# A change to a kernel

A Trainium2 kernel in raw Bass. Each change is traced through the code before it is run; then its result is given, and at the end why.

## The inputs

From the reference program:

~~~python
D_MODEL = 1024
BATCH = 1
SEQ = 512
DEPTH = 2
DEC_BATCH = 8
DEC_SEQ = 1
PAST_LEN = 4096
PAGE_SIZE = 128
D_MIX = D_MODEL
POOL_WIDTH = D_MIX // 4
POOL_WINDOWS = (2, 4, 8, 16)
POOL_GROUPS = len(POOL_WINDOWS)
POOL_GROUP_DIM = POOL_WIDTH // POOL_GROUPS
POOL_STATE = max(POOL_WINDOWS) - 1
MLSTM_WIDTH = D_MIX // 2
MLSTM_HEADS = 4
MLSTM_HEAD_DIM = MLSTM_WIDTH // MLSTM_HEADS
MLSTM_CHUNK = 128
GMLP_WIDTH = D_MIX // 4
GMLP_GROUPS = 4
GMLP_GROUP_DIM = GMLP_WIDTH // GMLP_GROUPS
GMLP_CHUNK = 128
D_IN = POOL_WIDTH + 4 * MLSTM_WIDTH + 2 * MLSTM_HEADS + 2 * GMLP_WIDTH
D_FF = 2816
N_EXPERTS = 8
TOP_K = 2
D_FF_EXPERT = 1408
PLE_DIM = 256
N_DENSE = (DEPTH + 1) // 2
N_MOE = DEPTH // 2
RMS_EPS = 1e-6
kernel_name = "hybrid_pool_mlstm_gmlp_decoder_step"
~~~

The reference program's inputs, by name, type and shape:

~~~text
x_prompt: float32 [1, 512, 1024]
x_sample: float32 [8, 1, 1024]
state_pool: float32 [2, 8, 15, 256]
state_mlstm_C: float32 [2, 8, 4, 128, 128]
state_mlstm_n: float32 [2, 8, 4, 128]
state_mlstm_m: float32 [2, 8, 4]
p_prompt: float32 [2, 1, 512, 256]
p_sample: float32 [2, 8, 1, 256]
norm_mix_pre: float32 [2, 1024]
norm_mix_post: float32 [2, 1024]
norm_ffn_pre: float32 [2, 1024]
norm_ffn_post: float32 [2, 1024]
norm_ple: float32 [2, 1024]
w_in: float32 [2, 1024, 2824]
pool_w: float32 [2, 4, 64, 64]
pool_scale: float32 [2, 256]
mlstm_b_i: float32 [2, 4]
mlstm_b_f: float32 [2, 4]
mlstm_norm_w: float32 [2, 512]
gmlp_norm_w: float32 [2, 256]
gmlp_ws: float32 [2, 4, 128, 128]
gmlp_bs: float32 [2, 4, 128]
w_out: float32 [2, 1024, 1024]
ffn_w_gate: float32 [1, 1024, 2816]
ffn_w_up: float32 [1, 1024, 2816]
ffn_w_down: float32 [1, 2816, 1024]
moe_router_w: float32 [1, 1024, 8]
moe_router_b: float32 [1, 8]
moe_w_gate: float32 [1, 8, 1024, 1408]
moe_w_up: float32 [1, 8, 1024, 1408]
moe_w_down: float32 [1, 8, 1408, 1024]
ple_w_gate: float32 [2, 1024, 1024]
ple_w_proj: float32 [2, 256, 1024]
~~~

## The kernel

This version passes the check below. Parts that the changes do not touch are left out, as marked.

~~~python
import concourse.bass as bass
from concourse import mybir
from contextlib import ExitStack
f32 = mybir.dt.float32
f32r = mybir.dt.float32r
u32 = mybir.dt.uint32
ACT = mybir.ActivationFunctionType
ALU = mybir.AluOpType
AXX = mybir.AxisListType.X
P = 128
DEPTH, DM, SEQ, NB = 2, 1024, 512, 8
TOK = SEQ + NB
HALF = TOK // 2
DC = DM // P
TT = SEQ // P
# ... lines 16 to 69 left out
def build(nc, A, O):
    ctx = ExitStack()
    with ctx:
        def sb(name, shape, dt=f32):
            return ctx.enter_context(nc.sbuf_tensor(name, shape, dt))
        def sem(name):
            return ctx.enter_context(nc.semaphore(name))
        x = sb("x", [P, DC, TOK])
        with nc.sbuf_tensor("hx_lo_b", [P, 2, DM], f32r) as hx_lo_b, nc.sbuf_tensor("in0r", [P, 5 * CAP + HALF - CAP], f32r) as in0r:
            pass
        with nc.sbuf_tensor("under_xg", [P, DC, TOK], f32), nc.sbuf_tensor("xg_hi", [P, DC, P], f32r) as xg_hi, \
                nc.sbuf_tensor("xg_lo", [P, DC, P], f32r) as xg_lo:
            pass
        with nc.sbuf_tensor("under_put7", [P, 17, TOK], f32), nc.sbuf_tensor("put7", [P, TOK], f32r) as put7, \
                nc.sbuf_tensor("put7x", [P, TOK], f32r) as put7x:
# ... lines 85 to 110 left out
        with nc.sbuf_tensor("h_hi", [P, DC, TOK], f32r) as h_hi, \
                nc.sbuf_tensor("h_lo", [P, DC, TOK], f32r) as h_lo:
            pass
        with nc.sbuf_tensor("y_hi", [P, DC, TOK], f32r) as y_hi, \
                nc.sbuf_tensor("y_lo", [P, DC, TOK], f32r) as y_lo:
            pass
        with nc.sbuf_tensor("htok", [P, 5, DM], f32) as htok:
            pass
        with nc.sbuf_tensor("rows_raw", [P, 5, DM], f32), nc.sbuf_tensor("hx_lo_a", [P, 3, DM], f32r) as hx_lo_a:
            pass
        ra = sb("region_a", [P, 2 * DC * TOK])
        with nc.sbuf_tensor("gu", [P, FCH, TOK], f32) as gu:
            pass
        with nc.sbuf_tensor("dw", [P, 6, DM], f32r) as dw, nc.sbuf_tensor("ring_more", [P, RING - 8, DM], f32) as ring_more:
            pass
        with nc.sbuf_tensor("rows", [H, 6, TOK], f32) as rows:
            pass
        with nc.sbuf_tensor("gu_hi", [P, FCH, TOK], f32r) as gu_hi, \
                nc.sbuf_tensor("gu_lo", [P, FCH, TOK], f32r) as gu_lo:
            pass
        with nc.sbuf_tensor("hx_hi", [P, 5, DM], f32r) as hx_hi:
# ... lines 132 to 135 left out
        with nc.sbuf_tensor("p_hi", [P, 2, TOK], f32r) as p_hi, \
                nc.sbuf_tensor("p_lo", [P, 2, TOK], f32r) as p_lo:
            pass
        rc = sb("region_c", [P, 2, 2, EXT])
        with nc.sbuf_tensor("wlo", [P, 4, KMAX * P], f32r) as wlo, nc.sbuf_tensor("whi", [P, 4, KMAX * P], f32r) as whi:
# ... lines 141 to 146 left out
        with nc.sbuf_tensor("ys1", [P, DM], f32) as ys1:
            pass
        with nc.sbuf_tensor("yhl", [P, 2, 2, P], f32r) as yhl, nc.sbuf_tensor("yxhl", [P, 2, 2, P], f32r) as yxhl:
# ... lines 150 to 176 left out
        rt_col = sb("rt_col", [P, 5])
# ... lines 178 to 275 left out
        def hx_lo(t):
            return hx_lo_a[:, t] if t < 3 else hx_lo_b[:, t - 3]
        def first_at(k):
            return (lin if k < 4 else aux)[:, k % 4, 0:CAP]
        def first_wide(k):
            return (lin if k < 4 else aux)[:, k % 4, 0:HALF]
        def xg_at(k):
            return aux[:, 2 if k >= 6 else 3, k % 3 * CAP:(k % 3 + 1) * CAP]
        def main_bank(b, r):
            return lin[:, 2 * (b % 2) + r]
# ... lines 286 to 310 left out
        lin = ctx.enter_context(nc.psum_tensor("lin", [P, 4, 512], f32))
        aux = ctx.enter_context(nc.psum_tensor("aux", [P, 4, 512], f32))
# ... lines 313 to 332 left out
            sem(s) for s in ("g_sq", "g_mean", "g_r", "g_ms_then_vn", "g_t", "g_ev", "g_mix", "g_y"))
        acol_t, acol_ok = sem("acol_t"), sem("acol_ok")
        st_k, st_den, st_d, st_num, st_mean, st_in, st_r, st_y = (
            sem(s) for s in ("st_k", "st_den", "st_d", "st_num", "st_mean", "st_in", "st_r", "st_y"))
        C_in = [sem("C_in0"), sem("C_in1")]
        C_st = sem("C_st")
        kq_ev, kq_st, k_in, q_in, cn_ready, cq_done = (
            sem(s) for s in ("kq_ev", "kq_st", "k_in", "q_in", "cn_ready", "cq_done"))
        kv_t, kv_ev, g_st, g_in, e_ready, e_mask, s_ready = (
            sem(s) for s in ("kv_t", "kv_ev", "g_st", "g_in", "e_ready", "e_mask", "s_ready"))
        nd_ready, nd_den, sq_then_rms, ms_ok, h_row, kw_ready, c_ready, c_ev, c_out = (
            sem(s) for s in ("nd_ready", "nd_den", "sq_then_rms", "ms_ok", "h_row", "kw_ready", "c_ready", "c_ev", "c_out"))
        hm, hr, hy2 = (sem(s) for s in ("hm", "hr", "hy2"))
# ... lines 346 to 353 stand in the diff
        xg_act, xg_dve, ys_act, ys_dve = sem("xg_act"), sem("xg_dve"), sem("ys_act"), sem("ys_dve")
        all_free, all_silu, all_gu = [sem("all_free0"), sem("all_free1")], sem("all_silu"), sem("all_gu")
        yx_t, y_stored, cb_b, cb_t, cb_acc = (
            sem(s) for s in ("yx_t", "y_stored", "cb_b", "cb_t", "cb_acc"))
        y_back = [sem(f"y_back{n}") for n in range(4)]
        moe_mm = sem("moe_mm")
        put_t, put_ok, oh_t, oh_acc = (sem(s) for s in ("put_t", "put_ok", "oh_t", "oh_acc"))
        rt_lg, rt_e, rt_gate, gb_mm, gb_ok, dw_hi, dw_lo = (
            sem(s) for s in ("rt_lg", "rt_e", "rt_gate", "gb_mm", "gb_ok", "dw_hi", "dw_lo"))
        out_st, y_st = sem("out_st"), sem("y_st")
        pp_mm, pp_ev = sem("pp_mm"), sem("pp_ev")
        ctx.enter_context(nc.allow_non_contiguous_dma(reason="per-head rows and state columns are a few words each"))
        block = ctx.enter_context(nc.Block())
# ... lines 367 to 471 left out
        def _(pool):
# ... lines 473 to 494 left out
            pool.memset(rt_col[:, :], 0.0)
# ... lines 496 to 499 left out
            for L in range(DEPTH):
# ... lines 501 to 533 left out
                def window(g):
# ... lines 535 to 551 left out
                    pool.tensor_tensor(gsq[lo:lo + 64, j, 0:SEQ], gsq[lo:lo + 64, j, 0:SEQ], zz, ALU.subtract).then_inc(pool_win, 1)
# ... lines 553 to 600 left out
                if L == 0:
# ... lines 602 to 605 left out
                    for n in range(NSLOT // P):
                        pool.dma_start(xflat[:, n].rearrange("p (a c) -> p a c", c=P), zeros).then_inc(x_zero, 16)
# ... lines 608 to 613 left out
                if L:
                    pool.wait_ge(rt_idx, 2)
                    pool.wait_ge(x_zero, 16 * (NSLOT // P))
                    for t in range(5):
                        n = P if t < TT else NB
                        pool.wait_ge(htok_ok, 5 + t + 1)
                        for k in range(2):
                            pool.indirect_dma_start(out=xslot[:, :], out_offset=bass.IndirectOffsetOnAxis(ap=idxu[0:n, t, k:k + 1], axis=0),
                                                    in_=htok[0:n, t, :], in_offset=None, bounds_check=NSLOT - 1,
                                                    oob_is_err=False).then_inc(xs_scat, 16)
                    pool.wait_ge(xs_scat, 16 * 10)
                    def load_slots(at):
                        pool.dma_start(xs[:, 0, :], xslot[at:at + P, :]).then_inc(xs_in, 16)
                        pool.dma_start(xs[0:CAP2, 1, :], xslot[at + P:at + CAP, :]).then_inc(xs_in, 16)
                    for e in range(NE):
                        pool.wait_ge(xg_t, e * DC + DC)
# ... lines 630 to 639 left out
                    pool.wait_ge(rt_idx, 3)
# ... lines 641 to 655 left out
        def _(pe):
            def mm(out, lhsT, rhs, start=True, stop=True):
                return nc.tensor.matmul(out, lhsT, rhs, start=start, stop=stop)
# ... lines 659 to 677 left out
            def spread(N):
# ... lines 679 to 682 left out
                last.then_inc(rn_t, 1)
# ... lines 684 to 719 left out
            def slab(q, par, s, kc, rhs_hi, rhs_lo, order=None, ready=None, out=None, frees=False):
# ... lines 721 to 723 left out
                if out is None:
                    out = lin[:, 2 * s:2 * s + 2]
# ... lines 726 to 741 left out
            def both(N, q, means):
# ... lines 743 to 745 left out
                for k in range(DC):
                    for s in range(2):
                        by_hi(N, q, s, k, lin[:, 2 * s:2 * s + 2])
                    if k:
                        for s in range(2):
                            by_lo(N, q, s, k - 1, lin[:, 2 * s:2 * s + 2])
                    two_means(means, k)
                for s in range(2):
                    by_lo(N, q, s, DC - 1, lin[:, 2 * s:2 * s + 2])
# ... lines 755 to 776 left out
            def project_p(L, n):
                q, s, b = ple_base(L), n // 4, n % 2
                w = 2 * (q % 2) + s
                if n % 4 == 0:
                    pe.wait_ge(lo_done, q * 2 + s + 1)
                if n < 2:
                    pe.wait_ge(pair_free[b], q)
                    pe.wait_ge(p_ok, 2 * L + 3)
                else:
                    pe.wait_ge(pp_ev, 6 * L + n - 1)
                for k in range(2):
                    at = slice((2 * (n % 4) + k) * P, (2 * (n % 4) + k + 1) * P)
                    for a in range(2):
                        o = lin[:, 2 * b + a, 0:HALF]
                        mm(o, whi[:, w, at], two(p_hi[:, k])[:, a], k == 0, False)
                        mm(o, whi[:, w, at], two(p_lo[:, k])[:, a], False, False)
# ... lines 793 to 798 stand in the diff
                    for i in range(TT):
                        nc.tensor.transpose(aux[:, 2, i * H:(i + 1) * H], rows[:, R_A, i * P:(i + 1) * P], ident[0:H, 0:H])
                    for i in range(TT):
                        nc.tensor.transpose(aux[:, 2, (TT + i) * H:(TT + i + 1) * H], rows[:, R_EM, i * P:(i + 1) * P], ident[0:H, 0:H])
                    mm(aux[:, 2, 2 * TT * H:2 * TT * H + 3 * H * NB], const[0:H, C_ONE:C_ONE + 1].to_broadcast([H, P]),
                       rows[:, R_F, 0:3 * H * NB]).then_inc(acol_t, 1)
                h = head_of(n, 8)
                if h is not None:
                    hn = H * L + h
                    pe.wait_ge(c_ev, hn + 1)
                    pe.wait_ge(h_row, hn + 1)
                    for t in range(TT):
                        last = nc.tensor.transpose(aux[:, 0, t * P:(t + 1) * P], z[:, Z_K + 3 * h, t * P:(t + 1) * P], ident)
                    last.then_inc(hm, 1)
# ... lines 813 to 889 left out
            for L in range(DEPTH):
# ... lines 891 to 897 left out
                def first_two(q):
# ... lines 899 to 905 left out
                    for s, k in steps:
# ... lines 907 to 918 left out
                        chunk_of_slab(q, s, k, lin[:, 2 * s:2 * s + 2])
                if L == 0:
                    pe.wait_ge(p_ok, 1)
                    for n in range(WARM):
                        mm(aux[:, 2 + n % 2, 0:HALF], p_hi[:, 0, 0:P], p_hi[:, 0, 0:HALF])
                for n in range(2 * WIN_P):
                    q = win_base(L) + n // 2
                    if n == 0:
                        first_two(q)
                    if n >= 2:
                        slab(q, q % 2, n % 2, DC, h_hi, h_lo, frees=n == 2 * WIN_P - 1)
                    mixers(L, n)
                stream(wout_base(L), WOUT_P, kcs("wout"), (yy, yy), order=Y_ORDER,
                       ready=lambda k: pe.wait_ge(y_ok, Y_PARTS * L + Y_ORDER.index(k) + 1))
                mean_of_sum(5 * L + 1)
# ... lines 934 to 939 stand in the diff
                        if c:
                            mean_by_tiles(5 * L + 2, c - 1)
                        if c >= 4:
                            pe.wait_ge(hx_ok, c - 3)
                        for t in range(TT):
                            last = nc.tensor.transpose(lin[:, c % 4, t * P:(t + 1) * P], x[:, c, t * P:(t + 1) * P], ident)
                        last.then_inc(hx_t, 1)
                    mean_by_tiles(5 * L + 2, DC - 1)
                    pe.wait_ge(rt_oh, 1)
                    for bank, src in ((0, glog), (1, rn_by_tile)):
                        nc.tensor.transpose(aux[:, bank, 0:P], src[:, 0:P], ident)
                        nc.tensor.transpose(aux[0:NB, bank, P:P + 32], src[0:32, P:P + NB], ident[0:32, 0:32]).then_inc(rt_lg, 1)
                    for c in range(DC):
                        if c % 4 == 0:
# ... lines 954 to 959 stand in the diff
                    for u in range(1, 6):
# ... lines 961 to 971 stand in the diff
                                        pe.wait_ge(htok_ok, t + 1)
                                    if k == 0 and part == 1:
                                        pe.wait_ge(in0_ok, t + 2)
                                    rows = hx_lo(t) if part else hx_hi[:, t]
                                    last = mm(first_wide(k), rows[0:n, k * P:(k + 1) * P], in0r[0:n, t * CAP:t * CAP + HALF], part == 0 and t == 0, part == 1 and t == 4)
                                if part:
                                    last.then_inc(xg_t, 1)
                            if part == 0:
                                last.then_inc(hx_t, 1)
                    def slots_in(e, ks):
                        for k in ks:
                            nc.tensor.transpose(xg_at(k)[:, 0:P], xs[:, 0, k * P:(k + 1) * P], ident)
                        for k in ks:
                            last = nc.tensor.transpose(xg_at(k)[:, P:CAP], xs[0:CAP2, 1, k * P:(k + 1) * P], ident[0:CAP2, 0:CAP2])
                        last.then_inc(xg_t, len(ks))
# ... lines 987 to 994 left out
                    def places():
                        pe.wait_ge(in0_ok, 7)
# ... lines 997 to 1080 left out
                    def down(e):
                        for ks in ((0, 1, 2, 3), (4, 5, 6, 7), (8, 9, 10)):
# ... lines 1083 to 1104 left out
                            if ks[0] == 0:
                                act_turned(e, 2)
                                pe.wait_ge(xs_in, (e + 1) * 32)
# ... lines 1108 to 1114 left out
                    def down_last(d, ks):
# ... lines 1116 to 1120 left out
                        for k in ks:
                            if k % 4 == 0:
                                pe.wait_ge(gu_ok, GU0 + 3 * (NE - 1) + k // 4 + 1)
                            last = mm(lin[:, (d + 2) % 4, 0:CAP], ring(n)[:, k * P:(k + 1) * P], gs[:, k], k == 0, k == FCH - 1)
# ... lines 1125 to 1160 left out
                    def experts_by_all():
# ... lines 1162 to 1172 left out
                        def gate_and_up(e):
# ... lines 1174 to 1177 left out
                            for b, wide in enumerate(BLOCKS):
# ... lines 1179 to 1181 left out
                                for c in range(wide):
                                    for r in range(2):
                                        pe.wait_ge(all_free[r], e * (FCH + DC // 2) + (4 * b + c + 1))
                                        for k in range(DC):
                                            w = ring(b * DC + k)[:, (r * wide + c) * P:(r * wide + c + 1) * P]
                                            for a in range(2):
                                                last = mm(lin[:, 2 * r + a, 0:HALF], w, two(hn(k))[:, a], k == 0, k == DC - 1)
# ... lines 1189 to 1200 left out
                        with pe.Fori(0, NE - 1) as e:
# ... lines 1202 to 1204 left out
                            for d in range(DC):
                                pe.wait_ge(all_free[d % 2], e * (FCH + DC // 2) + (FCH + d // 2 + 1))
                                for k in range(FCH):
                                    for a in range(2):
                                        last = mm(lin[:, 2 * (d % 2) + a, 0:HALF], down_slab(k, d),
# ... lines 1210 to 1214 left out
                        for d in range(DC):
                            n = GU_SLABS + d
                            pe.wait_ge(moe_in[n % RING], (NE - 1) * (16 * E_SLABS // RING) + 16 * 3)
                            pe.wait_ge(all_free[d % 2], (NE - 1) * (FCH + DC // 2) + (FCH + d // 2 + 1))
                            for k in range(FCH):
                                for a in range(2):
                                    last = mm(lin[:, 2 * (d % 2) + a, 0:HALF], ring(n)[:, k * P:(k + 1) * P], two(gu[:, k])[:, a], k == 0, k == FCH - 1)
                            last.then_inc(moe_done, 1)
                            nc.tensor.transpose(aux[0:NE, 0, 0:NE], ident[0:NE, 0:NE], ident[0:NE, 0:NE]).then_inc(yx_t, 1)
                        for e in range(NE - 1):
                            pe.wait_ge(xs_in, e * 32 + 32)
                            for k in range(DC):
                                nc.tensor.transpose(aux[0:NE, k % 2, 0:NE], ident[0:NE, 0:NE], ident[0:NE, 0:NE]).then_inc(xg_t, 1)
                        nc.tensor.transpose(aux[0:NE, 0, 0:NE], ident[0:NE, 0:NE], ident[0:NE, 0:NE]).then_inc(put_t, 1)
                        for h in range(9):
# ... lines 1230 to 1236 stand in the diff
                    with pe.If(fit == 0):
                        experts_by_all()
                    with pe.Else():
                        experts_by_slots()
                else:
                    for e in range(SLICES[0]):
                        b = ffn_base(0) + e * (GU_P + DOWN_P)
                        if e == 0:
                            pe.wait_ge(lo_done, b * 2 + 2)
                            for n in range(UNREAD):
                                mm(aux[:, 2 + n % 2, 0:HALF], whi[:, 2 * (b % 2), 0:P], two(p_hi[:, 0])[:, n % 2])
                            both(1, b, 2)
                            slab(b + 1, (b + 1) % 2, 0, DC, h_hi, h_lo, ready=spread_behind(2), out=aux[:, 2:4])
# ... lines 1250 to 1277 left out
                def two_gates():
                    q, out = ple_base(L) + 1, aux[:, 2:4]
                    pe.wait_ge(lo_done, q * 2 + 2)
                    for k in range(DC):
# ... lines 1282 to 1286 left out
                        if k >= 3:
                            chunk_of_slab(q, 1, k - 3, lin[:, 2:4])
# ... lines 1289 to 1292 left out
                    for k in range(DC - 3, DC):
                        if k == DC - 1:
                            spread(5 * L + 4)
                        chunk_of_slab(q, 1, k, lin[:, 2:4])
# ... lines 1297 to 1305 left out
        def _(act):
            def cp(out, in_, **k):
                return nc.scalar.activation(out, in_, ACT.Copy, **k)
# ... lines 1309 to 1336 left out
            def root(N):
                act.wait_ge(sq_used, (N + 1) * DC)
                if N in IN_FOUR:
                    nc.scalar.activation(rn4[:, :], aux[:, 0, 0:QUART], ACT.Ln, bias=epsc[:, :])
                    act.drain()
                    nc.scalar.activation(rn4[:, :], rn4[:, :], ACT.Exp, scale=-0.5).then_inc(sq_ready, 1)
                    act.wait_ge(rn_t, IN_FOUR.index(N) + 1)
                    cp(two(rn), aux[:, 0:2, 0:HALF]).then_inc(r_ready, 1)
                    return
                if N == 7:
# ... lines 1347 to 1349 left out
                    nc.scalar.activation(rn_by_tile[:, :], rn_by_tile[:, :], ACT.Exp, scale=-0.5).then_inc(r_ready, 1)
# ... lines 1351 to 1353 left out
                nc.scalar.activation(rn, rn, ACT.Exp, scale=-0.5).then_inc(r_ready, 1)
            def take_p(L, n):
# ... lines 1356 to 1360 left out
                cp(two(pp(L, n)), lin[:, 2 * b:2 * b + 2, 0:HALF]).then_inc(*((pair_free[b], 1) if n >= 6 else (pp_ev, 1)))
# ... lines 1362 to 1367 left out
            def new_h(N, w, ready, means=None, after=None):
                for c in range(DC):
                    ready(c)
                    cp(h_hi[:, c], x[:, c], scale=cols[:, w + c:w + c + 1]).then_inc(h_hi_ok, 1)
# ... lines 1372 to 1379 left out
            def rows_of(c):
                act.wait_ge(hx_t, c + 1)
                cp(htok[:, 0:TT, c * P:(c + 1) * P], lin[:, c % 4, :].rearrange("p (t d) -> p t d", d=P)).then_inc(hx_ok, 1)
            def round_y(k):
                cp(y_hi[:, k], z[:, y_from(k)]).then_inc(y_hi_ok, 1)
            def round_next(c):
                act.wait_ge(ple_x, c + 1)
                cp(h_hi[:, c], x[:, c], scale=cols[:, 8 + c:9 + c]).then_inc(h_hi_ok, 1)
            def rsqrt(out, in_, eps=True):
# ... lines 1389 to 1393 left out
                return nc.scalar.activation(out, out, ACT.Exp, scale=-0.5)
            def mixers(L, n):
                if n == 1:
# ... lines 1397 to 1404 left out
                    nc.scalar.activation(rows[:, R_EM], rows[:, R_EM], ACT.Exp, scale=-1.0)
                    act.drain()
                    nc.scalar.activation(rows[:, R_EM], rows[:, R_EM], ACT.Ln, bias=one[0:H]).then_inc(gate_act, 1)
                if n == 3:
                    act.wait_ge(gate_scan, L + 1)
                    nc.scalar.activation(rows[:, R_EM], rows[:, R_M], ACT.Exp, scale=-1.0)
# ... lines 1411 to 1413 left out
                    for h in range(H):
                        last = cp(rows[:, R_F, 3 * NB * h:3 * NB * (h + 1)].rearrange("p (r b) -> p r b", b=NB),
                                  rows[:, R_EM:R_A + 1, SEQ:TOK], scale=ident[0:H, h:h + 1])
# ... lines 1417 to 1422 left out
                if h is not None:
                    act.wait_ge(hm, H * L + h + 1)
                    cp(z[:, Z_Q + 3 * h, 0:SEQ], aux[:, 0, :], scale=cols[:, 84 + 4 * L + h:85 + 4 * L + h]).then_inc(hr, 1)
                h = head_of(n, 5)
                if h is not None:
# ... lines 1428 to 1435 left out
                    cp(ktok[:, :, :], aux[:, 2, :].rearrange("p (i d) -> p i d", d=P), scale=QS).then_inc(kv_ev, 1)
                    act.wait_ge(g_in, 16 * H * (L + 1))
                    if h == 0:
                        cp(gneg[:, :, :], z[:, Z_O:Z_O + H, P - 1:SEQ - P:P], scale=-1.0)
# ... lines 1440 to 1447 left out
                if h is not None:
# ... lines 1449 to 1454 left out
                    nc.scalar.activation(rms[:, :], rms[:, :], ACT.Exp, scale=-0.5).then_inc(sq_then_rms, 1)
# ... lines 1456 to 1463 left out
                if n == 18:
# ... lines 1465 to 1472 left out
                    nc.scalar.activation(gms[:, 0, :], gms[:, 0, :], ACT.Ln, scale=1.0 / 64, bias=epsc[:, :])
                    act.drain()
                    nc.scalar.activation(gms[:, :, :], gms[:, :, :], ACT.Exp, scale=-0.5).then_inc(g_r, 1)
                if n == 19:
                    act.wait_ge(pool_mm, 2 * L + 1)
                    act.wait_ge(out_st, 16 * (4 * L + 2))
                    for j in range(2):
                        last = cp(z[:, Z_POOL + j, 0:SEQ], aux[:, 3 * j, :], scale=cols[:, 80 + 2 * L + j:81 + 2 * L + j])
                    last.then_inc(pool_y, 1)
                if n == 20:
                    act.wait_ge(pool_mm, 2 * L + 2)
                    for j in range(2):
                        last = cp(z[:, Z_POOL + j, SEQ:TOK], aux[:, 3, NB * j:NB * (j + 1)], scale=cols[:, 80 + 2 * L + j:81 + 2 * L + j])
# ... lines 1486 to 1489 left out
                    nc.scalar.activation(sqS[:, :, :], sqS[:, :, :], ACT.Exp, scale=-0.5).then_inc(st_r, 1)
            for L in range(DEPTH):
# ... lines 1492 to 1495 left out
                else:
                    for c in range(DC):
                        act.wait_ge(x_in[c // 2], 16)
                        cp(h_hi[:, c], x[:, c], scale=cols[:, c:c + 1]).then_inc(h_hi_ok, 1)
# ... lines 1500 to 1507 left out
                for n in range(2 * WIN_P):
# ... lines 1509 to 1511 left out
                    if n == 2 * WIN_P - 1:
# ... lines 1513 to 1521 left out
                        nc.scalar.activation(z[:, n], z[:, n], ACT.Exp, scale=-1.0)
# ... lines 1523 to 1530 left out
                        nc.scalar.activation(z[:, n], z[:, n], ACT.Exp, scale=-1.0).then_inc(sig_o, 1)
                    elif n >= Z_O:
                        z_in(act, L, n)
                        nc.scalar.activation(z[:, n], z[:, n], ACT.Exp, scale=-1.0)
# ... lines 1535 to 1537 left out
                        nc.scalar.activation(z[:, n], z[:, n], ACT.Exp, scale=-1.0).then_inc(sig_o, 1)
# ... lines 1539 to 1543 left out
                def take_wout(s, q, i):
                    n = 2 * i + s
                    act.wait_ge(pe_slab, q * 2 + (s + 1))
                    square(5 * L + 1, n, lin[:, 2 * s:2 * s + 2, 0:HALF])
                    cp(two(acc[:, n]), lin[:, 2 * s:2 * s + 2, 0:HALF]).then_inc(pair_free[s], 1)
                    if n in P_AFTER:
                        j = P_AFTER.index(n)
                        act.wait_ge(p_in, 16 * (L + 1))
                        cp(p_hi[:, j], p_raw[:, j]).then_inc(p_hi_ok, 1)
# ... lines 1553 to 1558 left out
                act.wait_ge(m_out, 32 * (L + 1))
                act.wait_ge(out_st, 16 * 4 * (L + 1))
                act.wait_ge(c_out, 32 * H * (L + 1))
                act.wait_ge(C_st, 16 * H * (L + 1))
                if L == 0:
                    new_h(1, 32, added(0), 2)
                    root(2)
                if L:
                    cp(htok[:, TT, :].rearrange("p (a c) -> p a c", c=P), ident.rearrange("p (a c) -> p a c", a=1).to_broadcast([P, DC, P]),
                       scale=0.0)
                    for c in range(DC):
                        added(2 * L)(c)
                        square(5 * L + 2, c, two(x[:, c]))
                        if c:
# ... lines 1573 to 1584 stand in the diff
                        act.wait_ge(in0_ok, t + 2)
                        cp(htok[0:n, t, :], htok[0:n, t, :], scale=rt_col[0:n, t:t + 1]).then_inc(htok_ok, 1)
                    def square_acc7(d):
                        act.wait_ge(oh_acc, d + 1)
                        square(5 * L + 3, d, two(acc[:, d]))
                    def slot_act(e, k):
                        act.wait_ge(xg_t, e * DC + k + 1)
                        src = xg_at(k) if e else first_at(k)
                        cp(xg_hi[:, k], src[:, 0:P], scale=cols[:, 40 + k:41 + k])
                        cp(xgx[:, k], src[:, P:CAP], scale=cols[:, 40 + k:41 + k]).then_inc(xg_act, 1)
                    def round_dw(N):
                        e, n = divmod(N, E_SPLITS)
                        act.wait_ge(moe_in[n % RING], 16 * (3 * e + n // RING + 1))
                        if N >= 3:
# ... lines 1599 to 1621 left out
                    def rows7_act(d):
# ... lines 1623 to 1627 left out
                        cp(yhl[:, 0, d % 2], aux[:, 2 + d % 2, 0:P], scale=gcol[:, 0:1])
                        cp(yxhl[0:CAP2, 0, d % 2], aux[0:CAP2, 2 + d % 2, P:2 * P], scale=gcol[0:CAP2, 1:2]).then_inc(ys_act, 1)
# ... lines 1630 to 1642 left out
                    def weighted(t):
                        n = P if t < TT else NB
                        act.wait_ge(y_back[t % 4], 32 * (t // 4 + 1))
                        cp(yrow(t, 0)[0:n, :], yrow(t, 0)[0:n, :], scale=gwt[0:n, t, 0:1]).then_inc(put_ok, 1)
                    def experts_by_slots():
                        for e in range(NE):
                            for n in range(E_SPLITS if e < NE - 1 else GU_SLABS):
# ... lines 1650 to 1668 left out
                                if e == 0 and n == 6:
                                    cp(yxhl[:, :, :, :].rearrange("p r a c -> p (r a c)"), one.to_broadcast([P, 4 * P]), scale=0.0)
# ... lines 1671 to 1674 left out
                                if n == 3:
# ... lines 1676 to 1680 left out
                                    cp(put7x[:, :], one.to_broadcast([P, TOK]), scale=0.0)
# ... lines 1682 to 1689 left out
                        for d in range(DC):
# ... lines 1691 to 1701 left out
                            cp(ytb[:, 0], lin[:, (d + 2) % 4, 0:CAP]).then_inc(act_out, 1)
# ... lines 1703 to 1710 left out
                    def experts_by_all():
# ... lines 1712 to 1719 left out
                        with act.Fori(0, NE) as e:
                            act.wait_ge(gb_mm, e + 2)
                            cp(two(gb), aux[:, 2:4, 0:HALF]).then_inc(gb_ok, 1)
                            for i in range(FCH):
                                act.wait_ge(moe_mm, e * (2 * FCH) + (2 * i + 1))
                                act.wait_ge(all_gu, e * FCH + (i + 1))
                                nc.scalar.activation(two(sg), lin[:, 0:2, 0:HALF], ACT.Silu).then_inc(all_silu, 1)
# ... lines 1727 to 1740 left out
                    act.wait_ge(hx_t, DC + 2)
# ... lines 1742 to 1745 left out
                    act.wait_ge(rt_idx, 1)
# ... lines 1747 to 1815 left out
        def _(dve):
            def tt(out, a, b, op):
                return nc.vector.tensor_tensor(out, a, b, op)
            def stt(out, a, s, b, op0, op1):
                return nc.vector.scalar_tensor_tensor(out=out, in0=a, scalar=s, in1=b, op0=op0, op1=op1)
            def split(q, par, s, kc):
                slot = 2 * par + s
                dve.wait_ge(hi_done, q * 2 + (s + 1))
                tt(wlo[:, slot, 0:kc * P], wst[:, slot, 0:kc * P], whi[:, slot, 0:kc * P].bitcast(f32),
                   ALU.subtract).then_inc(lo_done, 1)
# ... lines 1826 to 1848 left out
            def low_h(N, w, c):
                dve.wait_ge(h_hi_ok, N * DC + c + 1)
                stt(h_lo[:, c], x[:, c], cols[:, w + c:w + c + 1], h_hi[:, c].bitcast(f32), ALU.mult, ALU.subtract).then_inc(h_ready, 1)
            def normed(N, w, h=None):
                for c in range(DC + 2):
                    if c < DC:
                        if N or c >= 2:
                            dve.wait_ge((x_even, x_odd)[c % 2], N * DC // 2 + c // 2)
                        stt(ut[:, c % 2], acc[:, c], cols[:, w + c:w + c + 1], rn, ALU.mult, ALU.mult).then_inc(ut_ready, 1)
# ... lines 1858 to 1864 left out
            def mixers(L, n):
# ... lines 1866 to 1871 left out
                if n == 2:
# ... lines 1873 to 1876 left out
                    stt(rows[:, R_F], rows[:, R_F], 0.0, rows[:, R_EM], ALU.min, ALU.subtract)
# ... lines 1878 to 1883 left out
                    tt(rows[:, R_A, 0:SEQ], rows[:, R_IG, 0:SEQ], rows[:, R_G, 0:SEQ], ALU.subtract)
                    dve.drain()
                    tt(rows[:, R_A, SEQ:TOK], rows[:, R_IG, SEQ:TOK], rows[:, R_M, SEQ:TOK], ALU.subtract)
                    tt(rows[:, R_G, 0:SEQ], rows[:, R_G, 0:SEQ], rows[:, R_M, 0:SEQ], ALU.subtract)
                    tt(rows[:, R_G, SEQ:TOK], tsm[:, :], rows[:, R_M, SEQ:TOK], ALU.subtract).then_inc(gate_scan, 1)
                if n == 3:
# ... lines 1890 to 1899 left out
                    for j in range(2):
                        last = stt(gsq[:, j, SEQ:TOK], gsq[:, j, SEQ:TOK], const[:, C_INVW + j:C_INVW + j + 1],
                                   z[:, Z_POOL + j, SEQ:TOK], ALU.mult, ALU.subtract)
                    last.then_inc(pool_v, 1)
                h = head_of(n, 6)
                if h is not None:
# ... lines 1906 to 1913 left out
                    stt(E[:, :, :], aux[:, 1, :].rearrange("p (i t) -> p i t", t=P), QS, E[:, :, :], ALU.mult, ALU.mult)
                    dve.wait_ge(c_ready, hn + 1)
                    nc.vector.tensor_copy(Cpre[:, 0], part_of_C(0))
                    for i in range(1, TT):
# ... lines 1918 to 1920 left out
                        last = stt(Cpre[:, i] if i < TT - 1 else Cout[:, :], Cpre[:, i - 1], since[:, i * P - 1:i * P], part_of_C(i), ALU.mult, ALU.add)
                    last.then_inc(c_ev, 1)
                    stt(kws[:, h, :], z[:, Z_K + 3 * h, SEQ:TOK], QS, dcs[:, h, 2, :], ALU.mult, ALU.mult)
                    stt(vws[:, h, :], z[:, Z_V + 3 * h, SEQ:TOK], QS, dcs[:, h, 2, :], ALU.mult, ALU.mult)
                h = head_of(n, 7)
                if h is not None:
# ... lines 1927 to 1930 left out
                    stt(pairs(dneg), pairs(den), -1.0, em_col[:, :, :, h], ALU.mult, ALU.max)
# ... lines 1932 to 1934 left out
                    stt(den[:, :], den[:, :], EPS, den[:, :], ALU.mult, ALU.mult)
# ... lines 1936 to 1938 left out
                    stt(rms[:, :], rms[:, :], 1.0 / DH, den[:, :], ALU.mult, ALU.add).then_inc(ms_ok, 1)
# ... lines 1940 to 1972 left out
                if n == 16:
                    dve.wait_ge(st_d, L + 1)
                    stt(qn[:, :, :], dS[:, :, :], -1.0, dcs[:, :, 0, :], ALU.mult, ALU.max)
# ... lines 1976 to 1985 left out
                if n == 19:
# ... lines 1987 to 1991 left out
                    for j in range(2):
                        last = stt(z[:, Z_GV + j, SEQ:TOK], z[:, Z_GV + j, SEQ:TOK], cols[:, 92 + 2 * L + j:93 + 2 * L + j],
                                   gms[:, 1, NB * j:NB * (j + 1)], ALU.mult, ALU.mult)
                    last.then_inc(g_ms_then_vn, 1)
                if n == 20:
                    dve.wait_ge(st_mean, L + 1)
                    stt(sqS[:, :, :], dS[:, :, :], EPS, aux[:, 0, 0:H * NB].rearrange("p (h b) -> p h b", b=NB),
# ... lines 1999 to 2003 left out
                    for j in range(2):
                        dve.wait_ge(g_mix, 2 * L + j + 1)
                        stt(gr[:, j, 0:SEQ].rearrange("p (i t) -> p i t", t=P), aux[:, 1 + j, :].rearrange("p (i t) -> p i t", t=P),
# ... lines 2007 to 2014 left out
                    for h in range(H):
                        last = stt(numS[:, h, :], numS[:, h, :], cols[:, 84 + 4 * L + h:85 + 4 * L + h], sqS[:, h, :], ALU.mult, ALU.mult)
            def rest_of_y(L, i):
                k = Y_ORDER[i]
                dve.wait_ge(y_hi_ok, Y_PARTS * L + i + 1)
                tt(y_lo[:, k], z[:, y_from(k)], y_hi[:, k].bitcast(f32), ALU.subtract).then_inc(y_ok, 1)
            dve.wait_ge(setup_pool, 1)
            for n in range(2):
                last = nc.vector.tensor_scalar(p_hi[:, 0, n * WARM_COLS:(n + 1) * WARM_COLS], rwx[:, 0:WARM_COLS], 0.0, None, ALU.mult)
# ... lines 2024 to 2026 left out
            for L in range(DEPTH):
# ... lines 2028 to 2039 left out
                for n in range(2 * WIN_P):
# ... lines 2041 to 2050 left out
                    tt(two(z[:, n]), lin[:, 2 * s:2 * s + 2, 0:HALF], two(rn), ALU.mult).then_inc(pair_free[s], 1)
# ... lines 2052 to 2061 left out
                def lo_of_p(s, q, i):
                    n = 2 * i + s
                    add_squares(5 * L + 1, n - 1)
                    if n in P_AFTER:
                        j = P_AFTER.index(n)
                        dve.wait_ge(p_hi_ok, 2 * L + j + 1)
                        tt(p_lo[:, j], p_raw[:, j], p_hi[:, j].bitcast(f32), ALU.subtract).then_inc(p_ok, 1)
# ... lines 2069 to 2071 left out
                dve.wait_ge(r_ready, 1 + 5 * L + 1)
                if L == 0:
                    normed(0, 16, (1, 32))
                    split(ffn_base(0) + 1, (ffn_base(0) + 1) % 2, 1, DC)
                else:
                    normed(2 * L, 16 + 8 * L)
                if L == 0:
                    for k in range(DC):
                        nc.vector.tensor_scalar(rwx[:, k * NE:(k + 1) * NE], rwf[:, k], cols[:, 40 + k:41 + k], None, ALU.mult)
                    nc.vector.tensor_scalar(base8[:, :], iota8[:, :], float(CAP), float(-1 - NSLOT), ALU.mult, ALU.add)
                else:
                    dve.wait_ge(r_ready, 1 + 5 * L + 2)
                    tt(glog[:, 0:P], aux[:, 2, 0:P], rn_by_tile[:, 0:P], ALU.mult)
# ... lines 2085 to 2091 stand in the diff
                       rb8.to_broadcast([P, TT, NE]), ALU.add)
                    tt(lg[0:NB, TT, :], aux[0:NB, 0, P:P + NE], rbias[0:NB, :], ALU.add)
                    dve.drain()
                    for t in range(5):
                        nc.vector.max(top[:, t], lg[:, t])
                    dve.drain()
                    for t in range(5):
                        nc.vector.max_index(topi[:, t], top[:, t], lg[:, t])
                    tt(gwt[:, :, 1], top[:, :, 1], top[:, :, 0], ALU.subtract).then_inc(rt_oh, 1)
                    dve.drain()
                    nc.vector.tensor_copy(topf[:, :, :], topi[:, :, :])
                    dve.drain()
                    for k in range(2):
                        tt(oh[:, k], iota8[:, :].rearrange("p (a e) -> p a e", a=1).to_broadcast([P, 5, NE]),
                           topf[:, :, k:k + 1].to_broadcast([P, 5, NE]), ALU.is_equal)
                    dve.drain()
                    nc.vector.tensor_scalar(oh[:, :, TT], oh[:, :, TT], const[:, C_VAL + TT:C_VAL + TT + 1], None, ALU.mult)
                    dve.drain()
# ... lines 2110 to 2115 stand in the diff
                    tt(in0r[:, 0:5 * CAP].rearrange("p (t s) -> p t s", s=CAP), iota1[:, :].rearrange("p (a s) -> p a s", a=1).to_broadcast([P, 5, CAP]),
                       slot0[:, :].rearrange("p (t a) -> p t a", a=1).to_broadcast([P, 5, CAP]), ALU.is_equal).then_inc(in0_ok, 1)
# ... lines 2118 to 2126 stand in the diff
                    dve.drain()
                    nc.vector.tensor_copy(fitu[:, 0:1], gtmp[:, 0, 0:1]).then_inc(rt_idx, 1)
                    def slot_dve(e, k):
                        dve.wait_ge(xg_act, e * DC + (min(k // 3 * 3 + 3, DC) if e else k + 1))
                        src = xg_at(k) if e else first_at(k)
                        stt(xg_lo[:, k], src[:, 0:P], cols[:, 40 + k:41 + k], xg_hi[:, k].bitcast(f32), ALU.mult, ALU.subtract).then_inc(xg_dve, 1)
                    def low_dw(N):
                        e, n = divmod(N, E_SPLITS)
                        dve.wait_ge(dw_hi, N + 1)
                        if N >= 3:
                            dve.wait_ge(moe_mm, N - 2)
                        if n == E_SPLITS - 1:
                            for h in range(2):
                                at = slice(h * (DM // 2), (h + 1) * (DM // 2))
                                last = tt(dw_part(1, N)[:, at], ring(n + h)[:, 0:DM // 2], dw_part(0, N)[:, at].bitcast(f32), ALU.subtract)
                            last.then_inc(dw_lo, 1)
                        else:
                            at = slice(0, width(n))
                            tt(dw_part(1, N)[:, at], ring(n)[:, at], dw_part(0, N)[:, at].bitcast(f32), ALU.subtract).then_inc(dw_lo, 1)
# ... lines 2146 to 2149 left out
                    def indices():
# ... lines 2151 to 2158 left out
                        nc.vector.tensor_copy(idxu[:, :, :], idxf[:, :, :]).then_inc(rt_idx, 1)
# ... lines 2160 to 2166 left out
                        nc.vector.tensor_copy(idxg[:, :, :], idxf[:, :, :]).then_inc(rt_idx, 1)
                        tt(gate7[:, :], gtmp[:, :, 2], gtmp[:, :, 3], ALU.add)
                if L:
# ... lines 2170 to 2179 left out
                    def low_gs(e, b):
# ... lines 2181 to 2186 left out
                        tt(gs_block(1, b), aux[:, 2, 0:P * wide].rearrange("p (j t) -> p j t", t=P), gs_block(0, b).bitcast(f32),
                           ALU.subtract).then_inc(gu_ok, 1)
                    def rows7_dve(d):
                        dve.wait_ge(ys_act, NE - 1 + d + 1)
                        stt(yhl[:, 1, d % 2], aux[:, 2 + d % 2, 0:P], gcol[:, 0:1], yhl[:, 0, d % 2].bitcast(f32), ALU.mult, ALU.subtract)
                        stt(yxhl[0:CAP2, 1, d % 2], aux[0:CAP2, 2 + d % 2, P:2 * P], gcol[0:CAP2, 1:2],
                            yxhl[0:CAP2, 0, d % 2].bitcast(f32), ALU.mult, ALU.subtract).then_inc(ys_dve, 1)
# ... lines 2194 to 2210 left out
                    def summed(t):
                        n = P if t < TT else NB
                        dve.wait_ge(put_ok, 2 + t + 1)
                        stt(yrow(t, 0)[0:n, :], yrow(t, 1)[0:n, :], gwt[0:n, t, 1:2], yrow(t, 0)[0:n, :], ALU.mult, ALU.add).then_inc(cb_b, 1)
                    def experts_by_slots():
                        for e in range(NE):
                            for n in range(E_SPLITS if e < NE - 1 else GU_SLABS):
# ... lines 2218 to 2236 left out
                                if e == NE - 2 and n == 4:
                                    tt(in0[:, :, :], iota1[:, :].rearrange("p (a s) -> p a s", a=1).to_broadcast([P, 5, CAP]),
                                       slot7[:, :].rearrange("p (t a) -> p t a", a=1).to_broadcast([P, 5, CAP]), ALU.is_equal).then_inc(in0_ok, 1)
# ... lines 2240 to 2246 left out
                        for d in range(DC):
# ... lines 2248 to 2258 left out
                            nc.vector.tensor_copy(ytb[:, 1], lin[:, (d + 2) % 4, 0:CAP]).then_inc(dve_out, 1)
# ... lines 2260 to 2271 left out
                    def experts_by_all():
# ... lines 2273 to 2281 left out
                        for k in range(DC):
                            last = stt(hn(k), x[:, k], cols[:, 40 + k:41 + k], rn, ALU.mult, ALU.mult)
# ... lines 2284 to 2292 left out
                        with dve.Fori(0, NE) as e:
                            nc.vector.tensor_copy(pick_e[:, :], ident[0:NE, bass.ds(e, 1)].to_broadcast([NE, P])).then_inc(rt_gate, 1)
                            dve.wait_ge(gb_ok, e + 2)
                            for i in range(FCH):
                                dve.wait_ge(moe_mm, e * (2 * FCH) + (2 * i + 2))
                                dve.wait_ge(all_silu, e * FCH + (i + 1))
                                tt(two(gt), two(sg), lin[:, 2:4, 0:HALF], ALU.mult).then_inc(all_free[1], 1)
# ... lines 2300 to 2303 left out
                            for d in range(DC):
                                s = d % 2
                                dve.wait_ge(yx_t, e * DC + (d + 1))
                                tt(two(acc[:, d]), two(acc[:, d]), lin[:, 2 * s:2 * s + 2, 0:HALF], ALU.add).then_inc(all_free[s], 1)
# ... lines 2308 to 2316 left out
                    dve.wait_ge(rt_idx, 1)
# ... lines 2318 to 2322 left out
                else:
                    for e in range(SLICES[0]):
                        b = ffn_base(0) + e * (GU_P + DOWN_P)
                        def take_gu0(s, q, i, at=lin[:, 0:2]):
# ... lines 2327 to 2333 left out
                            tt(two(gt), two(sg), lin[:, 2:4, 0:HALF], ALU.mult).then_inc(pair_free[1], 1)
                            dve.drain()
                            tt(gt, gt, rn, ALU.mult).then_inc(gt_ok, 1)
                            def rest():
                                dve.wait_ge(gu_hi_ok, i + (GU_P * e + 1))
                                tt(gu_lo[:, bass.ds(i, 1)].rearrange("p a t -> p (a t)"), gt,
                                   gu_hi[:, bass.ds(i, 1)].rearrange("p a t -> p (a t)").bitcast(f32), ALU.subtract).then_inc(gu_ok, 1)
                            return rest
                        def take_down0(s, q, i):
                            dve.wait_ge(pe_slab, q * 2 + (s + 1))
                            o = acc[:, bass.ds(i * 2 + s, 1)].rearrange("p a (b c) -> p (a b) c", c=HALF)
                            if e == 0:
                                nc.vector.tensor_copy(o, lin[:, 2 * s:2 * s + 2, 0:HALF]).then_inc(pair_free[s], 1)
                            else:
                                tt(o, o, lin[:, 2 * s:2 * s + 2, 0:HALF], ALU.add).then_inc(pair_free[s], 1)
                            if e == SLICES[0] - 1:
                                add_squares(3, 2 * i + s - 1)
                        if e == 0:
                            for i in range(2):
                                for s in range(2):
                                    rest = take_gu0(s, b + i, i, aux[:, 2:4] if i else lin[:, 0:2])
# ... lines 2355 to 2378 left out
                for n in range(DC):
# ... lines 2380 to 2389 left out
                    o = lin[:, 2 * s:2 * s + 2, 0:HALF] if n else aux[:, 2:4, 0:HALF]
# ... lines 2391 to 2491 left out
~~~

## The check

Each version is built for the chip and then run in the instruction-level simulator with its race detector on. The run must end, and the outputs must be finite and agree with the reference within bounds. A version can fail by a data race, a semaphore race, a deadlock, NaN or inf, wrong values, a read of memory that it has not written, or a refusal by the build. The simulator fills memory that was never written with NaN and refuses most reads of bytes that still belong to an earlier tile.

## Change 1, to the kernel above

~~~diff
--- before.py
+++ after.py
@@ -346,8 +346,8 @@
         sig_o, y_hi_ok, y_ok = sem("sig_o"), sem("y_hi_ok"), sem("y_ok")
         p_in, p_hi_ok, p_ok = sem("p_in"), sem("p_hi_ok"), sem("p_ok")
         gu_hi_ok, gu_ok = sem("gu_hi_ok"), sem("gu_ok")
-        hx_t, hx_ok, x_zero, rt_oh, rt_idx, xs_scat, xs_in, xg_t, rn_t = (
-            sem(s) for s in ("hx_t", "hx_ok", "x_zero", "rt_oh", "rt_idx", "xs_scat", "xs_in", "xg_t", "rn_t"))
+        hx_t, hx_ok, x_zero, rt_oh, rt_idx, xs_scat, xs_in, xg_t, rn_t, rt_root = (
+            sem(s) for s in ("hx_t", "hx_ok", "x_zero", "rt_oh", "rt_idx", "xs_scat", "xs_in", "xg_t", "rn_t", "rt_root"))
         htok_ok, in0_ok = sem("htok_ok"), sem("in0_ok")
         moe_in = [sem(f"moe_in{n}") for n in range(RING)]
         moe_done, act_out, dve_out = sem("moe_done"), sem("act_out"), sem("dve_out")
@@ -793,6 +793,9 @@
                     for a in range(2):
                         last = mm(lin[:, 2 * b + a, 0:HALF], wlo[:, w, at], two(p_hi[:, k])[:, a], False, k == 1)
                 last.then_inc(*((pe_slab, 1) if n % 4 == 3 else (pp_mm, 1)))
+            def unread(count, banks, turn):
+                for n in range(count):
+                    mm(banks[:, n % turn, 0:HALF], p_hi[:, 0, 0:P], p_hi[:, 0, 0:HALF])
             def mixers(L, n):
                 if n == 4:
                     pe.wait_ge(gate_act, 2 * L + 2)
@@ -934,6 +937,7 @@
                 if L:
                     pe.wait_ge(pair_free[0], ffn_base(1))
                     pe.wait_ge(pair_free[1], ffn_base(1))
+                    unread(20, lin, 4)
                     for c in range(DC):
                         pe.wait_ge((x_even, x_odd)[c % 2], DC * L + c // 2 + 1)
                         by_tiles(2, rwx[:, c * NE:c * NE + 32], x[:, c], c == 0, c == DC - 1)
@@ -954,6 +958,7 @@
                             pe.wait_ge(hx_ok, DC // 2 + 1 + c // 4)
                         last = nc.tensor.transpose(lin[0:NB, c // 4, (c % 4) * P:(c % 4 + 1) * P], x[:, c, SEQ:TOK], ident)
                     last.then_inc(hx_t, 1)
+                    unread(13, aux[:, 2:3], 1)
                     pe.wait_ge(rt_oh, 3)
                     o = aux[:, 3, 0:6 * NE]
                     nc.tensor.matmul(o, tri, msk.rearrange("p t e -> p (t e)"), start=True, stop=False, skip_group_check=True)
@@ -961,11 +966,12 @@
                         last = nc.tensor.matmul(o[:, u * NE:6 * NE], bcol(C_ONE), msk[:, 0:6 - u].rearrange("p t e -> p (t e)"),
                                                 start=False, stop=u == 5, skip_group_check=True)
                     last.then_inc(rt_lg, 1)
+                    unread(9, aux[:, 2:3], 1)
                     def first_slots_in():
                         for part in range(2):
                             for k in range(DC):
                                 if part == 0 and k == DC - 1:
-                                    pe.wait_ge(in0_ok, 2)
+                                    pe.wait_ge(in0_ok, 3)
                                 for t in range(5):
                                     n = P
                                     if k == 0 and part == 0:
@@ -1230,7 +1236,8 @@
                             nc.tensor.transpose(aux[0:NE, 0, 0:NE], ident[0:NE, 0:NE], ident[0:NE, 0:NE]).then_inc(cb_t, 1)
                         project_p(1, 0)
                         project_p(1, 1)
-                    pe.wait_ge(in0_ok, 1)
+                    pe.wait_ge(hx_ok, DC + 1)
+                    pe.wait_ge(in0_ok, 2)
                     first_slots_in()
                     pe.wait_ge(rt_idx, 1)
                     fit = pe.value_load(fitu[0:1, 0:1], min_val=0, max_val=1)
@@ -1573,12 +1580,15 @@
                             rows_of(c - 1)
                     root(5 * L + 2)
                     rows_of(DC - 1)
-                    act.wait_ge(hx_t, DC + 1)
-                    cp(htok[0:NB, TT, :].rearrange("p (a c) -> p a c", a=2), lin[0:NB, 0:2, :]).then_inc(hx_ok, 1)
                     act.drain()
+                    act.wait_ge(rt_root, 1)
+                    for t in range(5):
+                        if t == TT:
+                            act.wait_ge(hx_t, DC + 1)
+                            cp(htok[0:NB, TT, :].rearrange("p (a c) -> p a c", a=2), lin[0:NB, 0:2, :]).then_inc(hx_ok, 1)
+                            act.drain()
+                        cp(hx_hi[:, t], htok[:, t, :], scale=rt_col[:, t:t + 1]).then_inc(htok_ok, 1)
                     act.wait_ge(rt_oh, 2)
-                    for t in range(5):
-                        cp(hx_hi[:, t], htok[:, t, :], scale=rt_col[:, t:t + 1]).then_inc(htok_ok, 1)
                     nc.scalar.activation(gwt[:, :, 1], gwt[:, :, 1], ACT.Sigmoid).then_inc(rt_e, 1)
                     def scaled_rows(t):
                         n = P if t < TT else NB
@@ -2085,7 +2095,7 @@
                     tt(glog[:, P:P + NB], aux[:, 3, 0:NB], rn_by_tile[:, P:P + NB], ALU.mult).then_inc(rt_oh, 1)
                     dve.wait_ge(rt_lg, 2)
                     nc.vector.tensor_copy(rt_col[:, 0:TT], aux[:, 1, 0:P:32])
-                    nc.vector.tensor_copy(rt_col[0:NB, TT:TT + 1], aux[0:NB, 1, P:P + 1])
+                    nc.vector.tensor_copy(rt_col[0:NB, TT:TT + 1], aux[0:NB, 1, P:P + 1]).then_inc(rt_root, 1)
                     dve.wait_ge(rt_lg, 1)
                     rb8 = rbias[:, :].rearrange("p (a e) -> p a e", a=1)
                     tt(lg[:, 0:TT, :], aux[:, 0, 0:P].rearrange("p (t e) -> p t e", e=32)[:, :, 0:NE],
@@ -2110,6 +2120,10 @@
                     tt(msk[:, 0:5, :], oh[:, 0], oh[:, 1], ALU.add).then_inc(rt_oh, 1)
                     counts = aux[:, 3, 0:5 * NE].rearrange("p (t e) -> p t e", e=NE)
                     nc.vector.tensor_scalar(in0r[:, 5 * CAP:5 * CAP + HALF - CAP], iota1[:, 0:HALF - CAP], 0.0, None, ALU.mult)
+                    def rest_of_rows(t):
+                        dve.wait_ge(htok_ok, t + 1)
+                        stt(hx_lo(t), htok[:, t, :], rt_col[:, t:t + 1], hx_hi[:, t].bitcast(f32), ALU.mult, ALU.subtract).then_inc(in0_ok, 1)
+                    rest_of_rows(0)
                     dve.wait_ge(rt_lg, 3)
                     tt(slot0[:, :], counts[:, :, 0], msk[:, 0:5, 0], ALU.mult)
                     dve.drain()
@@ -2118,9 +2132,8 @@
                     nc.vector.tensor_scalar(fits[:, :], aux[:, 3, 5 * NE:6 * NE], float(CAP), None, ALU.is_le)
                     tt(rel[:, :, :], counts, base8[:, :].rearrange("p (a e) -> p a e", a=1).to_broadcast([P, 5, NE]), ALU.add)
                     tt(slot7[:, :], counts[:, :, NE - 1], msk[:, 0:5, NE - 1], ALU.mult)
-                    for t in range(5):
-                        dve.wait_ge(htok_ok, t + 1)
-                        stt(hx_lo(t), htok[:, t, :], rt_col[:, t:t + 1], hx_hi[:, t].bitcast(f32), ALU.mult, ALU.subtract).then_inc(in0_ok, 1)
+                    for t in range(1, 5):
+                        rest_of_rows(t)
                     dve.drain()
                     nc.vector.tensor_reduce(gtmp[:, 0, 0:1], fits[:, :], AXX, ALU.min)
                     tt(rel[:, :, :], rel[:, :, :], fits[:, :].rearrange("p (a e) -> p a e", a=1).to_broadcast([P, 5, NE]), ALU.mult)
~~~

### Trace

1. Hunks in order.
- 346: adds semaphore `rt_root`.
- 793: defines `unread(count, banks, turn)`, matmuls of `p_hi[:, 0]` into `banks[:, n % turn, 0:HALF]`.
- 934: `unread(20, lin, 4)` on PE after the two `pair_free` waits, L=1 only.
- 954: `unread(13, aux[:, 2:3], 1)` after the ninth `hx_t`.
- 961: `unread(9, aux[:, 2:3], 1)` after the third `rt_lg`; the wait before k = 7 goes from `in0_ok` 2 to 3.
- 1230: the wait before `first_slots_in` becomes `hx_ok` DC + 1 = 9 and `in0_ok` 2.
- 1573: ACT writes `hx_hi` rows 0..3 after `rt_root` 1, before its wait on `hx_t` 9; row 4 follows; the `rt_oh` 2 wait moves below the loop.
- 2085: the second `rt_col` copy increments `rt_root`.
- 2110, 2118: DVE makes `hx_lo(0)` before its `rt_lg` 3 wait, rows 1..4 afterwards.

2. `rt_root`. One increment, in the L=1 branch, and one wait for 1. It hangs on the second copy; the first, `rt_col[:, 0:TT]`, is ahead in DVE's queue, which the Trainium skill's tensor-engine page calls strict FIFO, and the DRAIN of its VectorE page makes the next op start after the pipe empties unless not held. Could the first copy finish after the second? The first has 4 columns, the second 1; both read `aux` bank 1 from partition 0 and write `rt_col` from partition 0, so neither overtakes on one datapath that writes in stream order. The same form, `last.then_inc` on a series, carries the kernel's other results. Rows 8..127 of `rt_col[:, 4]` come from `pool.memset(rt_col[:, :], 0.0)`, much earlier, and `rt_root` hands DVE's order after it to ACT just as `rt_oh` did.

3. Is there a wait cycle? ACT gives `hx_ok` 1..8 by `rows_of(0..7)`, then waits `rt_root`. DVE gives it after `rt_lg` 2; PE gives that after `rt_oh` 1, the glog product, which needs `r_ready` from `root(7)`, issued by ACT before `rows_of(7)`. PE then transposes the last tokens on `hx_ok` 5 and 6 and gives `hx_t` 9, without needing any `htok_ok`. ACT row 0 gives `htok_ok` 1, DVE's new row-0 step takes it, DVE goes on to `rt_lg` 3, which PE gives after `rt_oh` 3; msk's increment stands before `rest_of_rows(0)`. Row 4 needs `hx_t` 9, already independent. No cycle.

4. `rt_oh` counts: glog 1, the gwt subtraction 2, msk 3. Sigmoid on `gwt` still sits below the wait for 2.

5. `in0_ok` by hand. Before: `in0r` 1, rows 0..4 give 2..6. After: row 0 gives 1, `in0r` gives 2, rows 1..4 give 3..6; `in0` later still 7. PE part 0 reads `in0r` after 2: written. Part 1 waits t + 2: t = 0 at 2, row 0 was at 1; t = 1 at 3, row 1 exact; t = 4 at 6, exact. ACT's in-place scaling of `htok[t]` waits t + 2, so DVE's read of row t is done. All increments are DVE's, so no count mixes sources. `pe.wait_ge(in0_ok, 7)` is unaffected.

6. PSUM under `first_wide`. k = 0..3 write `lin` banks 0..3. ACT reads `lin[0:NB, 0:2]` with `hx_ok` 9. Formerly `htok_ok` covered this because ACT did the copy first; now `htok_ok` 1 comes earlier. Does PE overwrite bank 0 under that read? `pe.wait_ge(hx_ok, DC + 1)` stands before the call and closes it. k = 7 writes `aux` bank 3, which DVE reads for slot0, fits, rel and slot7. All four are issued before row 1, whose increment is 3, so the raised wait matches. At the old 2, the count would be reached with rel unread. Banks 0 and 1 of `aux` were read before msk.

7. `unread(20, lin, 4)`. Banks 0..3, columns 0..259, five times each. ACT's `take_wout` squares from `lin`, then copies with `pair_free`; both pairs are waited on at their last value. The following x transposes reuse the banks on PE itself, in order, and only from c = 4 on do they need `hx_ok`. No reader exists between.

8. Its operand `p_hi[:, 0]`. Who writes it at L=1? `cp(p_hi[:, j], p_raw[:, j])`, issued in `take_wout` after the `pair_free` increment of the same n. Can PE pass the waits before j = 0 is written? PE waits for both pairs, the last being n = 7 on ACT. If `P_AFTER[0]` is 0..6, the copy precedes n = 7's increment on ACT's FIFO. Only n = 7 would leave it open; the definition of `P_AFTER` is left out, and with two entries indexed in rising order the first is below 7. Later writers: `project_p(1, n)` reads `p_hi` at the end of the layer, so it must stay intact meanwhile. Both operands are f32r, the very form of the WARM loop: legal, 260 columns within one bank.

9. `unread(13, ...)` and `unread(9, ...)` on `aux` bank 2. The reader `tt(glog[:, 0:P], aux[:, 2, 0:P], ...)` comes before the `rt_oh` 1 increment, which PE waited for. DVE then reads banks 0, 1 and 3; none collides with bank 2. The counts group in bank 3 is left open nowhere across an unread matmul: 13 come before its start, 9 after its stop. `first_wide(6)` starts bank 2 afresh at t = 0.

10. ACT's earlier `hx_hi` writes. `htok` rows 0..3 come from `rows_of`, then `act.drain()`, then the read. Row 4 has copy, drain, read, with its zeroed part much earlier. `hx_hi` lies over the area shared with `gu_hi` and other views. Which readers did `rt_oh` 2 order that `rt_root` does not? Only DVE's lg, max and gwt work lies between, plus PE's x transposes; the stores are covered by the kept `m_out`, `out_st`, `c_out`, `C_st` waits, and PE's readers by `rt_lg` 2. The placement of lg, top and gwt is left out.

11. DVE's earlier `hx_lo(0)`: `hx_lo_a[:, 0]` lies at words 5120..6143 of region_a, clear of `htok` (0..5119). Its former users, h_lo and y_lo, are read by PE before `rt_lg` 2. `rt_col` was written several drains ago. `msk` still reaches slot0 with the `rt_lg` 3 wait between.

12. No fault emerges. The riskiest new accesses are the reads of `p_hi[:, 0]`, held by the wait on `pair_free[1]`, and PE's writes to `lin` banks 0 and 1, held by `pe.wait_ge(hx_ok, DC + 1)`. The renumbered `in0_ok` waits agree throughout. What remains is the unseen overlay and `P_AFTER`. The forecast is a pass.

Verdict before the run: it passes the check (chance of passing: 86 in 100).

### Result

The version passed the check.

## Why change 1 passed

A near version failed with a data race:

~~~text
PsumBankConflict: PSUM bank conflict (core 0): PE WRITE(lin) and the earlier Activation READ(lin) both use PSUM bank 0, partitions 0-31, and nothing orders them: the earlier instruction is Activation instruction #546 and engine PE is only synchronized with Activation instructions through #542.
Prior Instruction I-15105 : ACT Activation wait:S[hx_t]>=9 out=[dt.float32@htok_set+4096:[[5120, 8], [1, 1024]]] in=[dt.float32@lin_set:[[2048, 8], [1, 1024]], 0, 1, 0] func=ActivationFunctionType.Copy  update:S[hx_ok]++1
[cut]
~~~

From that version to this one:

~~~diff
--- before.py
+++ after.py
@@ -972,5 +972,5 @@
                             for k in range(DC):
                                 if part == 0 and k == DC - 1:
-                                    pe.wait_ge(in0_ok, 2)
+                                    pe.wait_ge(in0_ok, 3)
                                 for t in range(5):
                                     n = P
@@ -1237,4 +1237,5 @@
                         project_p(1, 0)
                         project_p(1, 1)
+                    pe.wait_ge(hx_ok, DC + 1)
                     pe.wait_ge(in0_ok, 2)
                     first_slots_in()
~~~

The place most easily broken is PE's reuse of `lin`. ACT's copy of the last tokens, from `lin[0:NB, 0:2, :]`, now comes after rows 0 to 3 of `hx_hi`, so `htok_ok` 1 no longer implies that it is done. `first_wide(0)` writes `lin` bank 0. The line that keeps this right is `pe.wait_ge(hx_ok, DC + 1)`: rows_of gives 8 increments and this copy gives the ninth.

The near version lacked that line. Its message names the ACT read with `wait:S[hx_t]>=9` and `S[hx_ok]++1` as #546, while PE was ordered only through #542. That number fits the row 0 copy, with rows 1 to 3 between (likely; the message does not name #542). The deciding rule, in the message and in the Trainium skill's PSUM page, is that two engines on one bank and 32-partition quadrant need an order.

The other differing line, `pe.wait_ge(in0_ok, 3)`, guards `aux` bank 3. `in0r` now gives `in0_ok` 2 before DVE reads that bank for `fits`, `rel` and `slot7`; row 1 gives 3 after them. The near version's wait for 2 would likely have failed there too (not run).

On a chip. No chip run of this version is shown, and a pass in the simulator leaves that open.

The trace in hindsight. The forecast was right. Step 6 decided it: it names both the `lin` bank 0 and 1 reader, closed by `hx_ok` 9, and the `aux` bank 3 reader, closed by `in0_ok` 3. Step 8 rests on the left-out `P_AFTER`, with rising order assumed. Step 10 rests on the unseen overlay of `hx_hi` and the placement of `lg`, `top` and `gwt`. Step 2 rests on a guess that the first `rt_col` copy cannot finish after the second. The pass settles these for the simulator only.

To carry over. When an engine's copy out of PSUM is moved later in its queue, or a counter's increments are renumbered, list every bank read that the old wait values implied and check that the next PE writer of each bank waits for a value that still comes after that read.
